# A change to a kernel

A Trainium2 kernel in Tile. Each change is traced through the code before it is run; then its result is given, and at the end why.

## The inputs

From the reference program:

~~~python
D_MODEL = 1024
BATCH = 1
SEQ = 1024
DEPTH = 2
CHUNK = 64
RW_HEAD_DIM = 64
RW_WIDTH = D_MODEL // 2
RW_HEADS = RW_WIDTH // RW_HEAD_DIM
DECAY_LORA = 64
AAA_LORA = 64
AT_HEAD_DIM = 64
AT_WIDTH = D_MODEL // 2
AT_HEADS = AT_WIDTH // AT_HEAD_DIM
LEFT_CHUNKS = 8
BAND_CHUNKS = LEFT_CHUNKS + 1
REL_CLIP = 2 * CHUNK
SG_CHUNK = 128
SG_WIDTH = D_MODEL
SG_GROUPS = 8
SG_GROUP_DIM = SG_WIDTH // SG_GROUPS
SHIFT_WIDTH = 3 * RW_WIDTH + DECAY_LORA + AAA_LORA
EVEN_IN = SHIFT_WIDTH + RW_WIDTH + 4 * AT_WIDTH
EVEN_MIX = RW_WIDTH + AT_WIDTH
ODD_IN = 3 * SG_WIDTH
RMS_EPS = 1e-6
LN_EPS = 1e-5
GN_EPS = 64e-5
NEG_INF = -1e30
kernel_name = "hybrid_rwkv7_chunkattn_gmlp_encoder"
_first_inputs = setup_inputs
_narrow_inputs = setup_inputs
~~~

The reference program's inputs, by name, type and shape:

~~~text
x: float32 [1, 1024, 1024]
norm_g: float32 [2, 1024]
w_in_e: float32 [1, 1024, 4224]
shift_mu: float32 [1, 1664]
rw_w0: float32 [1, 512]
rw_w2: float32 [1, 64, 512]
rw_a0: float32 [1, 512]
rw_a2: float32 [1, 64, 512]
rw_kk: float32 [1, 512]
rw_ka: float32 [1, 512]
rw_rk: float32 [1, 8, 64]
rw_lnx_g: float32 [1, 512]
rw_lnx_b: float32 [1, 512]
att_bias: float32 [1, 8, 257]
w_out_e: float32 [1, 1024, 1024]
w_in_o: float32 [1, 1024, 3072]
sg_ln_g: float32 [1, 1024]
sg_ln_b: float32 [1, 1024]
sg_w: float32 [1, 8, 128, 128]
sg_b: float32 [1, 8, 128]
w_out_o: float32 [1, 1024, 1024]
final_g: float32 [1024]
~~~

## The kernel

This version passes the check below. Parts that the changes do not touch are left out, as marked.

~~~python
from contextlib import ExitStack
import concourse.bass as bass
import concourse.tile as tile
from concourse import bass_utils, mybir
from concourse.masks import make_identity
from concourse._compat import with_exitstack
F32 = mybir.dt.float32
F32R = mybir.dt.float32r
I32 = mybir.dt.int32
BF16 = mybir.dt.bfloat16
AF = mybir.ActivationFunctionType
ALU = mybir.AluOpType
AX = mybir.AxisListType
PSUM = bass.MemoryType.PSUM
DRAM = bass.MemoryType.DRAM
P = 128
T = 1024
D = 1024
KO = 8
NPAIR = 4
C = 64
NPRE = 2
LEAD = 6
PFB = 10
SQB = 2
SLB = 1
SQT = 'bv'
SQTB = 2
VO = 0
YH = 0
YL = 1
XSB = 5
HTB = 3
WP = 0
YP = 1
LATE = 1
NPO = 1
QP = 48
FILLS = [5] * 4 + [3] * 4
QA = 12
QB = [120, 24, 24, 24]
QC = [[8, 8, 8]] * 4
W0SCALE = 0.6065306597126334
def f32(ap):
    return ap.bitcast(F32)
def rsqrt_small(nc, pool, out, v, tag):
    shp = list(v.shape)
    t = pool.tile(shp, F32, tag=tag, name="rsq_t")
    nc.vector.tensor_single_scalar(out.bitcast(I32), v.bitcast(I32), 1, op=ALU.arith_shift_right)
    nc.vector.tensor_scalar(out.bitcast(I32), out.bitcast(I32), -1, 0x5F3759DF, op0=ALU.mult, op1=ALU.add)
    if shp[1] == 1:
        h = pool.tile(shp, F32, tag=tag + "h", name="rsq_h")
        nc.vector.tensor_single_scalar(h, v, -0.5, op=ALU.mult)
    for _ in range(3):
# ... lines 55 to 61 left out
def trunk_kernel(
    ctx, tc, x, norm_g, w_in_e, shift_mu, rw_w0, rw_w2, rw_a0, rw_a2, rw_kk, rw_ka, rw_rk,
    rw_lnx_g, rw_lnx_b, att_bias, w_out_e, w_in_o, sg_ln_g, sg_ln_b, sg_w, sg_b,
    w_out_o, final_g, out, dbg=None,
):
# ... lines 67 to 69 left out
    cp = ctx.enter_context(tc.tile_pool(name="const", bufs=1))
    dr = ctx.enter_context(tc.tile_pool(name="dram", bufs=1, space=DRAM))
    xp = ctx.enter_context(tc.tile_pool(name="xn", bufs=1, side="right"))
    pf_ = ExitStack()
    fl = pf_.enter_context(tc.tile_pool(name="fl", bufs=1, side="right"))
    ident = cp.tile([P, P], F32, name="ident")
    make_identity(nc, ident)
    gmask = cp.tile([P, P], F32, name="gmask")
    nc.vector.memset(gmask, 1.0)
# ... lines 79 to 84 left out
    rows = [
        (norm_g.rearrange("a (r c) -> (a r) c", c=P), 16),
# ... lines 87 to 95 left out
    ]
    nrow = sum(n for _, n in rows)
    pi = ExitStack()
    ca = pi.enter_context(tc.tile_pool(name="ca", bufs=1))
    p0_ = ExitStack()
    p0 = p0_.enter_context(tc.tile_pool(name="p0", bufs=1))
    prow = ca.tile([P, P], F32, name="prow")
    bones = ca.tile([P, P], F32R, name="bones")
    nc.gpsimd.memset(prow, 0.0)
    nc.gpsimd.memset(prow[0:64, 0:64], 1.0)
    nc.gpsimd.memset(prow[64:128, 64:128], 1.0)
    nc.gpsimd.tensor_copy(bones, prow)
    nc.gpsimd.memset(prow, 0.0)
    ones = ca.tile([P, 1], F32, name="ones")
    nc.gpsimd.memset(ones, 1.0)
    smask = ca.tile([P, 8, 64], F32, name="smask")
    nc.gpsimd.memset(smask, 1.0)
    nc.gpsimd.memset(smask[:, :, 0:1], 0.0)
    o = 0
    offs = []
    for ap, n in rows:
        offs.append(o)
        o += n
    def load_params():
        for (ap, n), o in zip(rows, offs):
            nc.sync.dma_start(prow[o:o + n, :], ap)
        w2a2 = p0.tile([P, 512], F32, name="w2a2")
        nc.sync.dma_start(w2a2[0:64, :], rw_w2[0])
        nc.sync.dma_start(w2a2[64:128, :], rw_a2[0])
        lw_ = p0.tile([P, 512], F32R, name="lw_")
        nc.gpsimd.tensor_copy(w2s[0:64], w2a2[0:64])
        nc.gpsimd.tensor_copy(a2s[64:128], w2a2[64:128])
        nc.gpsimd.tensor_tensor(lw_[0:64], w2a2[0:64], f32(w2s[0:64]), op=ALU.subtract)
        nc.gpsimd.tensor_tensor(lw_[64:128], w2a2[64:128], f32(a2s[64:128]), op=ALU.subtract)
        nc.gpsimd.tensor_copy(w2s[64:128], lw_[0:64])
        nc.gpsimd.tensor_copy(a2s[0:64], lw_[64:128])
    par = cp.tile([P, nrow], F32, name="par")
    O_G, O_MU, O_W0, O_A0, O_KK, O_KA, O_RK, O_LG, O_LB, O_SG = offs
    def col(off, j):
        return par[:, off + j:off + j + 1]
    w2s = ca.tile([P, 512], F32R, name="w2s")
    a2s = ca.tile([P, 512], F32R, name="a2s")
    omm = cp.tile([P, 13], F32, name="omm")
    hw0 = cp.tile([P, 4], F32, name="hw0")
    ha0 = cp.tile([P, 4], F32, name="ha0")
    hka = cp.tile([P, 4], F32, name="hka")
    oka = cp.tile([P, 4], F32, name="oka")
    hlg = cp.tile([P, 4], F32, name="hlg")
    hlb = cp.tile([P, 4], F32, name="hlb")
    hsg = cp.tile([P, 8], F32, name="hsg")
    hrk = cp.tile([P, 4], F32, name="hrk")
    def derive():
        nc.vector.tensor_scalar(omm, par[:, O_MU:O_MU + 13], -1.0, 1.0, op0=ALU.mult, op1=ALU.add)
        for dst, off in ((hw0, O_W0), (ha0, O_A0), (hka, O_KA), (hrk, O_RK), (hlg, O_LG), (hlb, O_LB)):
            nc.vector.tensor_single_scalar(dst, par[:, off:off + 4], 0.5, op=ALU.mult)
        nc.vector.tensor_single_scalar(hsg, par[:, O_SG:O_SG + 8], 0.5, op=ALU.mult)
        nc.vector.tensor_scalar(oka, par[:, O_KA:O_KA + 4], -0.5, 1.0, op0=ALU.mult, op1=ALU.add)
    def dtile(name, shape):
        return dr.tile(shape, F32, name=name)
# ... lines 155 to 166 left out
    def load_w(wp, src, c0, n=P, bufs=2, rp=None):
        wh = wp.tile([P, KO, n], F32R, tag="wh", name="wh", bufs=bufs)
        wl = wp.tile([P, KO, n], F32R, tag="wl", name="wl", bufs=bufs)
        src = src[:, c0:c0 + n].rearrange("(k p) c -> p k c", p=P)
        for i in range(2):
            ks = slice(4 * i, 4 * i + 4)
            raw = (rp or wp).tile([P, 4, n], F32, tag="wraw", name="wraw", bufs=2)
            nc.sync.dma_start(raw, src[:, ks])
            nc.scalar.copy(wh[:, ks], raw)
            nc.gpsimd.tensor_tensor(wl[:, ks], raw, f32(wh[:, ks]), op=ALU.subtract)
        return wh, wl
    def run(steps):
        for _ in steps:
            pass
    class Fill:
        def __init__(self):
            self.steps, self.mark, self.fresh = None, None, False
            self.order = mybir.DependencyInfo(mybir.DependencyClass.NoSync, mybir.DependencyReason.SCHED_ONLY)
        def pump(self, n, mark):
            self.mark, self.fresh = mark, True
            for _ in range(n):
                next(self.steps, None)
            self.mark = None
        def __call__(self, inst, start):
            if self.mark is not None and (self.fresh or start):
                tc.add_manual_dep(inst.ins, self.mark.ins.name, self.order, reason="issue order")
                self.fresh = False
    fill = Fill()
    def mm3_steps(ps, ah, al, bh, bl, nk=KO):
        for k in range(nk):
            fill(nc.tensor.matmul(ps, lhsT=ah(k), rhs=bh(k), start=(k == 0), stop=False), k == 0)
            yield
            fill(nc.tensor.matmul(ps, lhsT=ah(k), rhs=bl(k), start=False, stop=False), False)
            yield
            fill(nc.tensor.matmul(ps, lhsT=al(k), rhs=bh(k), start=False, stop=(k == nk - 1)), False)
            if k < nk - 1:
                yield
    def mm3(*args):
        run(mm3_steps(*args))
    xH = xp.tile([P, KO, T], F32R, tag="xH", name="xH")
    xL = xp.tile([P, KO, T], F32R, tag="xL", name="xL")
    pw = ExitStack()
    wp = pw.enter_context(tc.tile_pool(name="wts", bufs=2, side="right"))
    pa = ExitStack()
    ps_acc = pa.enter_context(tc.tile_pool(name="ps_acc", bufs=2, space=PSUM))
    pr = ExitStack()
    ps_m = pr.enter_context(tc.tile_pool(name="ps_m", bufs=2, space=PSUM))
    ps_zy = pr.enter_context(tc.tile_pool(name="ps_zy", bufs=1, space=PSUM))
    ps_u = pr.enter_context(tc.tile_pool(name="ps_u", bufs=1, space=PSUM))
    ps_s = pr.enter_context(tc.tile_pool(name="ps_s", bufs=1, space=PSUM))
    ps_x = pr.enter_context(tc.tile_pool(name="ps_x", bufs=1, space=PSUM))
    def rms_scale(pool, xt, xs):
        ssq = pool.tile([P, 1], F32, tag="ssq", name="ssq", bufs=3)
        rstd = pool.tile([P, 1], F32, tag="rstd", name="rstd", bufs=3)
        sq = xs if xs is not xt else pool.tile([P, D], BF16, tag="junk", name="junk", bufs=2)
        nc.scalar.activation(sq, xt, AF.Square, accum_out=ssq)
        nc.vector.tensor_scalar(ssq, ssq, 1.0 / D, 1e-6, op0=ALU.mult, op1=ALU.add)
        rsqrt_small(nc, pool, rstd, ssq, "rsq0")
        nc.vector.tensor_scalar_mul(xs, xt, rstd)
    def norm_t(psp, tag, xss, goff, xH, xL, hf):
        sl = slice(hf * 512, hf * 512 + 512)
        for c in range(KO):
            pst = psp.tile([P, 4, P], F32, tag=tag, name="pst")
            for i in range(4):
                nc.tensor.transpose(pst[:, i], xss[i][:, c * P:(c + 1) * P], ident)
            pf = pst.rearrange("p a b -> p (a b)")
            nc.scalar.activation(xH[:, c, sl], pf, AF.Copy, scale=col(goff, c))
            nc.vector.scalar_tensor_tensor(
                xL[:, c, sl], pf, col(goff, c), f32(xH[:, c, sl]), op0=ALU.mult, op1=ALU.subtract)
    xt0 = [p0.tile([P, D], F32, tag="xt", name="xt", bufs=8) for _ in range(8)]
    for t in range(4):
        nc.sync.dma_start(xt0[t], x[t * P:(t + 1) * P, :])
    load_params()
    w_lora = load_w(wp, w_in_e[0], 1536)
    for t in range(4, 8):
        nc.sync.dma_start(xt0[t], x[t * P:(t + 1) * P, :])
    psp = ps_zy.tile([P, P], F32, tag="zy", name="psp")
    nc.tensor.transpose(psp, prow, ident)
    nc.vector.tensor_copy(par, psp[:, 0:nrow])
    derive()
    for hf in range(2):
        for xt in xt0[4 * hf:4 * hf + 4]:
            rms_scale(p0, xt, xt)
        norm_t(ps_m, "m", xt0[4 * hf:4 * hf + 4], O_G, xH, xL, hf)
    p0_.close()
    def proj_cm(*args, **kw):
        run(proj_steps(*args, **kw))
    def proj_steps(src, c0, evac, w=None, step=512):
        wh, wl = w or load_w(wp, src, c0)
        for hf in range(2):
            ps = ps_acc.tile([P, 512], F32, tag="acc", name="acc")
            for o in range(0, 512, step):
                sl = slice(hf * 512 + o, hf * 512 + o + step)
                yield from mm3_steps(ps[:, o:o + step], lambda k: wh[:, k, :], lambda k: wl[:, k, :],
                                     lambda k: xH[:, k, sl], lambda k: xL[:, k, sl])
                if o + step < 512:
                    yield
            evac(ps, hf)
            yield
    pcs = cp.tile([P, 16, 4], F32, name="pcs")
    ra = pi.enter_context(tc.tile_pool(name="ra", bufs=2, reuse_waits="tile"))
    def shifted(dsts, j):
        prev = [None]
        def evac(ps, hf):
            tm = ra.tile([P, 513], F32, tag="tm", name="tm", bufs=2)
            nc.scalar.activation(tm[:, 1:513], ps, AF.Copy, scale=col(O_MU, j))
            if hf == 0:
                nc.gpsimd.memset(tm[:, 0:1], 0.0)
            else:
                nc.gpsimd.tensor_copy(tm[:, 0:1], prev[0][:, 512:513])
            prev[0] = tm
            nc.vector.scalar_tensor_tensor(
                dsts[hf], ps, omm[:, j:j + 1], tm[:, 0:512], op0=ALU.mult, op1=ALU.add)
        return evac
    def gate_evac(dst):
        def evac(ps, hf):
            gt = fl.tile([P, 2, 512], F32, tag="gt", name="gt", bufs=2)
            nc.scalar.activation(gt[:, 0], ps, AF.Tanh, scale=0.5)
            nc.vector.scalar_tensor_tensor(gt[:, 1], gt[:, 0], 1.0, ps, op0=ALU.add, op1=ALU.mult)
            nc.sync.dma_start(dst[:, hf * 512:hf * 512 + 512], gt[:, 1])
        return evac
    xw = ra.tile([P, T], F32R, tag="xw", name="xw", bufs=1)
    xa = ra.tile([P, T], F32R, tag="xa", name="xa", bufs=1)
    xl = ra.tile([P, T], F32R, tag="xl", name="xl", bufs=1)
    wad = [ra.tile([P, 512], F32, tag="lw", name="wad", bufs=2) for _ in range(2)]
    sh_wad = shifted(wad, 12)
    def lora_evac(ps, hf):
        sh_wad(ps, hf)
        sl = slice(hf * 512, hf * 512 + 512)
        w, a = wad[hf][0:64], wad[hf][64:128]
        nc.scalar.activation(w, w, AF.Tanh)
        nc.scalar.copy(xw[0:64, sl], w)
        nc.scalar.copy(xa[64:128, sl], a)
        nc.gpsimd.tensor_tensor(xl[0:64, sl], w, f32(xw[0:64, sl]), op=ALU.subtract)
        nc.gpsimd.tensor_tensor(xl[64:128, sl], a, f32(xa[64:128, sl]), op=ALU.subtract)
        nc.gpsimd.tensor_copy(xw[64:128, sl], w)
        nc.gpsimd.tensor_copy(xa[0:64, sl], a)
    proj_cm(w_in_e[0], 1536, lora_evac, w_lora)
    BIG = 1e30
    sk = dr.tile([8, P, 512], F32, name="sk")
    bQ_d = [dr.tile([P, 256], F32, name=f"bQ_d{h}") for h in range(8)]
    bTap = lambda h: bass.AP(sk.tensor, sk.offset + 128 + h * P * 512, [[511, P], [1, 256]])
    def att_tables():
        ab = ra.tile([8, 257], F32, tag="tb", name="ab", bufs=3)
        nc.sync.dma_start(ab, att_bias[0])
        ext = ra.tile([8, 384], F32, tag="tb", name="ext", bufs=3)
        nc.vector.memset(ext, 0.0)
        nc.vector.tensor_scalar(ext[:, 0:257], ab, ab[:, 256:257], -1.0, op0=ALU.subtract, op1=ALU.mult)
        nc.sync.dma_start(sk[:, :, 0:384], ext.unsqueeze(1).to_broadcast([8, P, 384]))
        for h in range(8):
            bt_ = ra.tile([P, 256], F32, tag="tb", name="bt_", bufs=3)
            nc.sync.dma_start(bt_, bTap(h))
            nc.vector.memset(bt_[64:128, 0:64], BIG)
            pt = ps_u.tile([P, 256], F32, tag="uy", name="pt")
            nc.tensor.transpose(pt[:, 128:256], bt_[:, 0:128], ident)
            nc.tensor.transpose(pt[:, 0:128], bt_[:, 128:256], ident)
            bq_ = ra.tile([P, 256], F32, tag="tb", name="bq_", bufs=3)
            nc.scalar.copy(bq_, pt)
            nc.sync.dma_start(bQ_d[h], bq_)
    wT_d = dr.tile([P, 2, 8, P], F32, name="wT_d")
    Rb_d = dr.tile([P, 8, P], F32, name="Rb_d")
    def spatial_tables():
        for g in range(0, 8, 2):
            tb = lambda shape, dt=F32: ra.tile(shape, dt, tag="tb", name="tb", bufs=3)
            sw = tb([P, 2, P])
            nc.sync.dma_start(sw, sg_w[0, g:g + 2].rearrange("g i j -> i g j"))
            pt = ps_u.tile([P, 2, P], F32, tag="uy", name="pt")
            for i in range(2):
                nc.tensor.transpose(pt[:, i], sw[:, i], ident)
            wT = tb([P, 2, P])
            nc.scalar.copy(wT, pt)
# ... lines 338 to 341 left out
            wTl = tb([P, 2, P])
            nc.gpsimd.tensor_tensor(wTl, wT, f32(wTh), op=ALU.subtract)
            nc.sync.dma_start(wT_d[:, 1, g:g + 2], wTl)
            psr = ps_u.tile([1, 2, P], F32, tag="uy", name="psr")
# ... lines 346 to 352 left out
            psR = ps_u.tile([P, 2, P], F32, tag="uy", name="psR")
# ... lines 354 to 357 left out
            nc.sync.dma_start(Rb_d[:, g:g + 2], Rb)
    c3 = lambda t_: t_.rearrange("p (a b) -> p a b", b=64)
    for p in range(NPAIR):
        rT = [ra.tile([P, 512], F32, tag="rT", name="rT", bufs=4) for _ in range(2)]
        kT = [ra.tile([P, 512], F32, tag="kT", name="kT", bufs=4) for _ in range(2)]
        vT = [ra.tile([P, 512], F32, tag="vT", name="vT", bufs=4) for _ in range(2)]
        proj_cm(w_in_e[0], 512 + p * P, shifted(kT, 4 + p))
        proj_cm(w_in_e[0], p * P, shifted(rT, p))
        proj_cm(w_in_e[0], 1024 + p * P, shifted(vT, 8 + p))
        rs = ra.tile([P, T], F32, tag="rs", name="rs", bufs=1)
        for hf in range(2):
            sq = ra.tile([P, 512], F32, tag=SQT, name="sq", bufs=SQTB)
            nc.scalar.activation(sq, kT[hf], AF.Square, scale=col(O_KK, p))
            psn = ps_m.tile([P, 512], F32, tag="m", name="psn")
            sqh = ra.tile([P, 512], F32R, tag="sqh", name="sqh", bufs=SQB)
            nc.scalar.activation(sqh, kT[hf], AF.Square, scale=col(O_KK, p))
            sql = ra.tile([P, 512], F32R, tag="sql", name="sql", bufs=SLB)
            nc.vector.tensor_tensor(sql, sq, f32(sqh), op=ALU.subtract)
            nc.tensor.matmul(psn, lhsT=bones, rhs=sqh, start=True, stop=False)
            nc.tensor.matmul(psn, lhsT=bones, rhs=sql, start=False, stop=True)
            nc.vector.tensor_single_scalar(rs[:, hf * 512:hf * 512 + 512], psn, 1e-24, op=ALU.max)
        nc.scalar.activation(rs, rs, AF.Ln)
        nc.scalar.activation(rs, rs, AF.Exp, scale=-0.5)
        for hf in range(2):
            tsl = slice(hf * 512, hf * 512 + 512)
            psl = slice(p * P, p * P + P)
            r, k, v = rT[hf], kT[hf], vT[hf]
            psw = ps_m.tile([P, 512], F32, tag="m", name="psw")
            nc.tensor.matmul(psw, lhsT=w2s[:, psl], rhs=xw[:, tsl], start=True, stop=False)
            nc.tensor.matmul(psw, lhsT=w2s[0:64, psl], rhs=xl[0:64, tsl], start=False, stop=True)
            lw = ra.tile([P, 512], F32, tag="lw", name="lw", bufs=2)
            nc.scalar.activation(lw, psw, AF.Tanh, scale=0.5, bias=hw0[:, p:p + 1])
            nc.vector.tensor_scalar(lw, lw, -0.5 * W0SCALE, -0.5 * W0SCALE, op0=ALU.mult, op1=ALU.add)
            cs = ra.tile([P, 512], F32, tag="cs", name="cs", bufs=2)
            nc.vector.tensor_tensor_scan(
                cs, smask.rearrange("p a b -> p (a b)"), lw, 0.0, op0=ALU.mult, op1=ALU.add)
            e1 = ra.tile([P, 8, 65], F32, tag="e1", name="e1", bufs=2)
            nc.gpsimd.memset(e1[:, :, 0:1], 1.0)
            nc.scalar.activation(e1[:, :, 1:65], c3(cs), AF.Exp)
            em = ra.tile([P, 512], F32, tag="em", name="em", bufs=2)
            nc.scalar.activation(em, cs, AF.Exp, scale=-1.0)
            nc.gpsimd.tensor_copy(pcs[:, 8 * hf:8 * hf + 8, p], e1[:, :, 64])
            psa = ps_m.tile([P, 512], F32, tag="m", name="psa")
            nc.tensor.matmul(psa, lhsT=a2s[:, psl], rhs=xa[:, tsl], start=True, stop=False)
            nc.tensor.matmul(psa, lhsT=a2s[64:128, psl], rhs=xl[64:128, tsl], start=False, stop=True)
            ta = ra.tile([P, 512], F32, tag="ta", name="ta", bufs=2)
            nc.scalar.activation(ta, psa, AF.Tanh, scale=0.5, bias=ha0[:, p:p + 1])
            km = ra.tile([P, 512], F32, tag="km", name="km", bufs=2)
            nc.vector.tensor_scalar(km, ta, hka[:, p:p + 1], oka[:, p:p + 1], op0=ALU.mult, op1=ALU.add)
            nc.vector.tensor_scalar(ta, ta, 0.5, 0.5, op0=ALU.mult, op1=ALU.add)
            nc.gpsimd.tensor_tensor(km, km, k, op=ALU.mult)
            kn = ra.tile([P, 512], F32, tag="kn", name="kn", bufs=2)
            nc.vector.scalar_tensor_tensor(kn, k, col(O_KK, p), rs[:, tsl], op0=ALU.mult, op1=ALU.mult)
            ar = ra.tile([P, 8, P], F32, tag="ar", name="ar", bufs=2)
            bk = ra.tile([P, 8, P], F32, tag="bk", name="bk", bufs=2)
# ... lines 413 to 421 left out
            kmh = ra.tile([P, 512], F32R, tag="sqh", name="kmh", bufs=SQB)
            nc.scalar.copy(kmh, km)
            kml = ra.tile([P, 512], F32R, tag="sql", name="kml", bufs=SLB)
            nc.gpsimd.tensor_tensor(kml, km, f32(kmh), op=ALU.subtract)
            psb = ps_m.tile([P, 512], F32, tag="m", name="psb")
            nc.tensor.matmul(psb, lhsT=bones, rhs=kmh, start=True, stop=False)
            mark = nc.tensor.matmul(psb, lhsT=bones, rhs=kml, start=False, stop=True)
            b_ = ra.tile([P, 512], F32, tag="bv", name="bv", bufs=2)
# ... lines 430 to 432 left out
            psv = ps_m.tile([P, 512], F32, tag="m", name="psv")
            for i in range(4):
                nc.tensor.transpose(psv[:, i * P:(i + 1) * P], v[:, i * P:(i + 1) * P], ident)
            vt = ra.tile([P, 4, P], F32, tag="vt", name="vt", bufs=2)
            nc.scalar.copy(vt.rearrange("p a b -> p (a b)"), psv)
# ... lines 438 to 445 left out
    re_ = pe.enter_context(tc.tile_pool(name="re", bufs=1, reuse_waits="tile"))
    rb = p2.enter_context(tc.tile_pool(name="rb", bufs=1, side="right", reuse_waits="tile"))
    quart = [dict() for _ in range(4)]
    Sst = [rb.tile([P, 4, P], F32, name=f"S{i}") for i in range(2)]
    for i in range(2):
        nc.gpsimd.memset(Sst[i], 0.0)
    def stage_a(q):
# ... lines 453 to 456 left out
        def rest(cg, bk, g, bt, uv):
            c0 = 4 * q + 2 * cg
            for i in range(2):
                nc.gpsimd.tensor_tensor(
                    bk[:, :, i, :], bk[:, :, i, :], pcs[:, c0 + i, :].unsqueeze(2).to_broadcast([P, 4, P]), op=ALU.mult)
            for pj in range(2):
                pst = ps_m.tile([P, 4, P], F32, tag="m", name="pst")
                for j in range(2):
                    for i in range(2):
                        nc.tensor.transpose(pst[:, 2 * j + i], bk[:, 2 * pj + j, i, :], ident)
                nc.scalar.copy(bt[:, 2 * pj:2 * pj + 2].rearrange("p j i t -> p (j i) t"), pst)
                psk = ps_m.tile([64, 2, 2, P], F32, tag="m", name="psk")
                for i in range(2):
                    for j in range(2):
                        for h in range(2):
                            hs = slice(64 * h, 64 * h + 64)
                            nc.tensor.matmul(psk[:, i, j, hs], lhsT=g[64:128, 2 * pj + j, i, h, 0:64],
                                             rhs=uv[64:128, i, 2 * pj + j, hs], start=True, stop=True)
                nc.scalar.copy(uv[0:64, :, 2 * pj:2 * pj + 2, :], psk)
        for cg in range(2):
            o = 4 * q + 2 * cg
            uv = rq.tile([P, 2, 4, P], F32, tag="uv", name="uv", bufs=2)
            ar = rq.tile([P, 4, 2, P], F32, tag="ar", name="ar", bufs=2)
            bk = (rb if q == 0 and cg else re_).tile(
# ... lines 481 to 486 left out
            g = rq.tile([P, 4, 2, 2, P], F32, tag="G", name="G", bufs=2)
            bt = rq.tile([P, 4, 2, P], F32, tag="bt", name="bt", bufs=2)
            for pj in range(2):
                psg = [ps_m.tile([P, 4, P], F32, tag="m", name=f"psg{h}") for h in range(2)]
# ... lines 491 to 509 left out
    def stage_b(q):
        d = quart[q]
        nd = dr.tile([2, 32, 32, 32], F32, tag="nd", name="nd", bufs=2)
        nd2 = dr.tile([2, 32, 32, 32], F32, tag="nd2", name="nd2", bufs=2)
# ... lines 514 to 518 left out
        nb = re_.tile([P, 32, 32], F32, tag="nb", name="nb", bufs=1)
# ... lines 520 to 522 left out
        nq = re_.tile([P, 16, 32], F32, tag="nq", name="nq", bufs=1)
# ... lines 524 to 526 left out
        tmp = re_.tile([P, 128], F32, tag="nbt", name="nbt", bufs=1)
# ... lines 528 to 543 left out
        nt = re_.tile([96, 2, 16, 32], F32, tag="nt", name="nt", bufs=1)
        xs = re_.tile([96, 512], F32, tag="nq", name="xs", bufs=1)
# ... lines 546 to 548 left out
        psx = ps_x.tile([96, 512], F32, tag="x", name="psx")
# ... lines 550 to 555 left out
        psx2 = ps_x.tile([96, 512], F32, tag="x", name="psx2")
# ... lines 557 to 564 left out
    def stage_c(q):
        d = quart[q]
        yt = [rb.tile([P, 512], F32, tag="yt", name="yt", bufs=2) for _ in range(2)]
        d["yt"] = yt
        ph = [(p, h, slice(64 * h, 64 * h + 64)) for p in range(NPAIR) for h in range(2)]
        for c in range(4):
# ... lines 571 to 575 left out
            zy = ps_zy.tile([P, 4, P], F32, tag="zy", name="zy")
# ... lines 577 to 580 left out
            z = rb.tile([64, 4, P], F32, tag="z", name="z", bufs=1)
# ... lines 582 to 584 left out
            uy = ps_u.tile([P, 4, P], F32, tag="uy", name="uy")
# ... lines 586 to 590 left out
            ss = ps_s.tile([P, 4, 64], F32, tag="ss", name="ss")
# ... lines 592 to 603 left out
    def stage_d(q):
        for a in range(2):
            yt = quart[q]["yt"][a]
            y3 = yt.rearrange("p (h n) -> p h n", n=64)
            st = rb.tile([P, 8], F32, tag="st", name="st", bufs=2)
            nc.vector.reduce_sum(st, y3, axis=AX.X)
            nc.vector.tensor_single_scalar(st, st, 1.0 / 64, op=ALU.mult)
            cen = rb.tile([P, 8, 64], F32, tag="cen", name="cen", bufs=2)
            nc.gpsimd.tensor_tensor(cen, y3, st.unsqueeze(2).to_broadcast([P, 8, 64]), op=ALU.subtract)
            sq = rb.tile([P, 8, 64], F32, tag="cen", name="sq", bufs=2)
            nc.scalar.activation(sq, cen, AF.Square)
            vr = rb.tile([P, 8], F32, tag="vr", name="vr", bufs=2)
            nc.vector.reduce_sum(vr, sq, axis=AX.X)
            nc.vector.tensor_scalar(vr, vr, 1.0 / 64, 64e-5, op0=ALU.mult, op1=ALU.add)
            rg = rb.tile([P, 8], F32, tag="rg", name="rg", bufs=2)
# ... lines 619 to 623 left out
            psy = ps_x.tile([P, 4, P], F32, tag="x", name="psy")
            for p in range(NPAIR):
                nc.tensor.transpose(psy[:, p], c4[:, p], ident)
            bg = rb.tile([P, 4, 2, P], F32, tag="bg", name="bg", bufs=1)
# ... lines 628 to 634 left out
    def split_evac(dst, scale, o):
        def evac(ps, hf):
            hl = fl.tile([P, 2, 512], F32R, tag="gt", name="hl", bufs=2)
            nc.scalar.activation(hl[:, o], ps, AF.Copy, scale=scale)
            nc.vector.scalar_tensor_tensor(hl[:, 1 - o], ps, scale, f32(hl[:, o]), op0=ALU.mult, op1=ALU.subtract)
            nc.sync.dma_start(dst[:, :, hf * 512:hf * 512 + 512].rearrange("x p t -> p x t"), f32(hl))
        return evac
    def vb_evac(p):
        def evac(ps, hf):
            vs = fl.tile([P, 512], F32, tag="gt", name="vs", bufs=2)
            nc.scalar.activation(vs, ps, AF.Copy, scale=0.5)
            pv = ps_acc.tile([P, 4, 2, 64], F32, tag="acc", name="pv")
            for i in range(4):
                nc.tensor.transpose(pv[:, i].rearrange("p h d -> p (h d)"), vs[:, i * P:(i + 1) * P], ident)
            vv = fl.tile([P, 4, 2, 2, 64], F32R, tag="gt", name="vv", bufs=2)
            nc.scalar.copy(vv[:, :, :, 0], pv)
            nc.vector.tensor_tensor(vv[:, :, :, 1], pv, f32(vv[:, :, :, 0]), op=ALU.subtract)
            nc.sync.dma_start(
                vb_d[p][hf * 512:hf * 512 + 512].rearrange("(a t) h x d -> t a (h x d)", t=P),
                f32(vv).rearrange("p a h x d -> p a (h x d)"))
        return evac
    def att_steps(p, step=512):
        for c0, evac, in ((2176, split_evac(q_d[p], -0.125, 1)),
                          (2688, split_evac(k_d[p], 1.0, 0)),
                          (3200, vb_evac(p)), (3712, gate_evac(gb_d[p]))):
            yield from proj_steps(w_in_e[0], c0 + p * P, evac, step=step)
    ready = set()
    def early_steps():
        for p in range(NPAIR):
            yield from att_steps(p)
            ready.add(p)
# ... lines 666 to 681 left out
    al = pb.enter_context(tc.tile_pool(name="al", bufs=1, reuse_waits="tile"))
    heads = [dict() for _ in range(8)]
    def att_load(h):
        d = heads[h]
        p, hs = h // 2, slice(64 * (h % 2), 64 * (h % 2) + 64)
        bQ = al.tile([P, 256], F32, tag="bQ", name="bQ", bufs=2)
        T1q = al.tile([64, T], F32R, tag="T1q", name="T1q", bufs=2)
        T2q = al.tile([P, T], F32R, tag="T2q", name="T2q", bufs=2)
        T1k = al.tile([64, T], F32R, tag="T1k", name="T1k", bufs=2)
        T2k = al.tile([P, T], F32R, tag="T2k", name="T2k", bufs=2)
# ... lines 692 to 696 left out
        mr = al.tile([P, 2, 8], F32, tag="mr", name="mr", bufs=2)
        sm = al.tile([P, 2, 8], F32, tag="sm", name="sm", bufs=2)
        fm = al.tile([P, 8], F32, tag="fm", name="fm", bufs=2)
        vb = al.tile([P, 8, P], F32R, tag="vb", name="vb", bufs=2)
# ... lines 701 to 712 left out
    at = pb.enter_context(tc.tile_pool(name="at", bufs=1, reuse_waits="tile"))
    pq = ExitStack()
    ps_t = pq.enter_context(tc.tile_pool(name="ps_t", bufs=6 - NPO, space=PSUM, reuse_waits="tile"))
    ps_po = pq.enter_context(tc.tile_pool(name="ps_po", bufs=NPO, space=PSUM, reuse_waits="tile"))
    late = []
    def sums_row(d, mr, sm, half_):
        sl = slice(4 * half_, 4 * half_ + 4)
        nc.vector.tensor_tensor(sm[:, 0, sl], sm[:, 0, sl], sm[:, 1, sl], op=ALU.add)
        nc.vector.reciprocal(mr[:, 1, sl], sm[:, 0, sl])
        pt = ps_t.tile([4, P], F32, tag="s", name="ptm")
        nc.tensor.transpose(pt, mr[:, 1, sl], ident)
        rr = at.tile([4, P], F32, tag="rr", name="rr", bufs=2)
        nc.vector.tensor_copy(rr, pt)
        rd = dr.tile([4 * P], F32, tag="rd", name="rd", bufs=6)
        nc.sync.dma_start(rd.rearrange("(j c) -> j c", c=P), rr)
        d["rd"].append(rd)
    def att_a(h):
# ... lines 730 to 737 left out
        def scores(dst, qs, ks):
            nc.tensor.matmul(dst, lhsT=T1q[:, qs], rhs=T1k[:, ks], start=True, stop=False)
            nc.tensor.matmul(dst, lhsT=T2q[:, qs], rhs=T2k[:, ks], start=False, stop=True)
        for j in range(8):
# ... lines 742 to 744 left out
            pf = at.tile([P, 640], F32, tag="pf", name="pf", bufs=PFB)
# ... lines 746 to 748 left out
            if one:
                sc = ps_t.tile([P, 512], F32, tag="s", name="sc")
                sf, sn = sc[:, 0:nf], sc[:, nf:nf + nw]
                scores(sc[:, 0:nf + nw], qs, slice(f0 * P, (j + 1) * P))
            if nf:
                if not one:
                    sf = ps_t.tile([P, 384], F32, tag="s", name="sf")
# ... lines 756 to 759 left out
            if not one:
                sn = ps_t.tile([P, 256], F32, tag="s", name="sn")
# ... lines 762 to 777 left out
    def att_b(h):
# ... lines 779 to 781 left out
        if hh == 0:
            d["yb"] = [at.tile([P, 512], F32, tag="yb", name="yb", bufs=3) for _ in range(2)]
        for half_ in range(2):
# ... lines 785 to 787 left out
            po = ps_po.tile([P, 512], F32, tag="po", name="po")
            groups = [[0], [1, 3], [2]] if half_ == 0 else [[4], [3], [2, 0], [1, 6], [5, 7]]
            for n, grp in enumerate(groups):
                st = ps_t.tile([P, 512], F32, tag="s", name="st")
                ph = at.tile([P, 512], F32R, tag="ph", name="ph", bufs=3)
                pl = at.tile([P, 512], F32R, tag="pl", name="pl", bufs=3)
                o, outs = 0, []
                for kb in grp:
                    lo, hi = max(kb, q0), min(kb + 4, q0 + 3)
                    outs.append((kb, slice(o, o + (hi + 1 - lo) * P), slice((lo - q0) * P, (hi + 1 - q0) * P)))
                    for j in range(lo, hi + 1):
                        k0 = (kb - max(0, j - 4)) * P
                        nc.tensor.transpose(st[:, o:o + P], pfs[j][:, k0:k0 + P], ident)
                        o += P
                nc.scalar.copy(ph[:, 0:o], st[:, 0:o])
                nc.vector.tensor_tensor(pl[:, 0:o], st[:, 0:o], f32(ph[:, 0:o]), op=ALU.subtract)
                for i, (kb, is_, os_) in enumerate(outs):
                    nc.tensor.matmul(po[:, os_], lhsT=vb[:, kb], rhs=ph[:, is_], start=(n == 0), stop=False)
# ... lines 806 to 808 left out
                if h == 7 and late and half_ == 1:
                    sums_row(*late.pop())
                yield last
            lo_ = at.tile([64, 512], F32, tag="lo", name="lo", bufs=1)
            nc.scalar.copy(lo_, po[64:128, :])
            nc.vector.tensor_tensor(yb[64 * hh:64 * hh + 64, :], po[0:64, :], lo_, op=ALU.add)
            if hh == 1:
                gb = at.tile([P, 512], F32, tag="gb", name="gb", bufs=2)
                nc.sync.dma_start(gb, gb_d[p][:, tok])
                rc = at.tile([P, 512], F32, tag="rc", name="rc", bufs=2)
# ... lines 819 to 827 left out
    def place_wout(*pools):
        return ([t_[:, k] for t_ in pools[0::2] for k in range(t_.shape[1])],
                [t_[:, k] for t_ in pools[1::2] for k in range(t_.shape[1])])
    def load_wout(pool, src, k, hi=nc.scalar.copy, lo=None):
        raw = pool.tile([P, D], F32, tag="wraw", name="wraw", bufs=2)
        nc.sync.dma_start(raw, src[k * P:(k + 1) * P, :])
        hi(WH[k], raw)
        (lo or (nc.vector if k % 2 else nc.gpsimd)).tensor_tensor(WL[k], raw, f32(WH[k]), op=ALU.subtract)
    def out_steps(t, ps_o, src, k0, parts, resid, ht, hp, hi=nc.scalar.copy, lo=nc.vector):
        tok = slice(t * P, t * P + P)
        yh, yl = [], []
        k1 = 0
        for i, nk in enumerate(parts):
            raw = op.tile([P, nk, P], F32, tag=f"yraw{i}", name="yraw", bufs=2)
            nc.sync.dma_start(raw, src[k1:k1 + nk, :, tok].rearrange("k p c -> p k c"))
            h_ = op.tile([P, nk, P], F32R, tag=f"yh{i}", name="yh", bufs=2)
            l_ = op.tile([P, nk, P], F32R, tag=f"yl{i}", name="yl", bufs=2)
            hi(h_, raw)
            lo.tensor_tensor(l_, raw, f32(h_), op=ALU.subtract)
            yh += [h_[:, k] for k in range(nk)]
            yl += [l_[:, k] for k in range(nk)]
            k1 += nk
        for n in range(2):
            ns = slice(512 * n, 512 * n + 512)
            xt = hp.tile([P, 512], F32, tag="res", name="res", bufs=2)
            nc.sync.dma_start(xt, resid(t)[:, ns])
            ps = ps_o.tile([P, 512], F32, tag="acc", name="acc")
            yield from mm3_steps(ps, lambda k: yh[k], lambda k: yl[k],
                                 lambda k: WH[k0 + k][:, ns], lambda k: WL[k0 + k][:, ns], k1)
            ht[n] = xt if ht[n] is None else ht[n]
            nc.vector.tensor_tensor(ht[n], ps, xt, op=ALU.add)
            yield
    def out_proj(*args):
        run(out_steps(*args))
    po_ = ExitStack()
    def fill_steps():
        nonlocal WH, WL, op
        yield from early
        pw.close()
        pf_.close()
        WH, WL = place_wout(xp.tile([P, KO, D], F32R, tag="xH", name="WH"),
                            xp.tile([P, KO, D], F32R, tag="xL", name="WL"))
        op = po_.enter_context(tc.tile_pool(name="op", bufs=1, side="right"))
# ... lines 871 to 874 left out
        for t in range(8):
            ht = [None, None]
            yield from out_steps(t, ps_acc, ya_d, 0, [4], lambda t: x[t * P:(t + 1) * P, :], ht, op, *yeng)
            for n in range(2):
                nc.sync.dma_start(hp_d[t][:, 512 * n:512 * n + 512], ht[n])
            if t < 4:
                load_wout(op, w_out_e[0], 4 + t, *weng)
    WH = WL = op = None
    fill.steps = fill_steps()
    a_steps = (None for h in range(8) for _ in att_a(h))
    for _ in range(LEAD):
        next(a_steps)
        fill.pump(QA, mark0)
    for h in range(8):
        for inst in att_b(h):
            fill.pump(FILLS[h], inst)
            next(a_steps, None)
    run(fill.steps)
    po_.close()
    pq.close()
# ... lines 895 to 898 left out
    xp2 = pc_.enter_context(tc.tile_pool(name="xn2", bufs=1, reuse_waits="tile"))
    xH2 = xp2.tile([P, KO, T], F32R, name="xH2")
    xL2 = xp2.tile([P, KO, T], F32R, name="xL2")
    lp = ctx.enter_context(tc.tile_pool(name="lp", bufs=1, side="right", reuse_waits="tile"))
    wpv = ExitStack()
    wvs = [wpv.enter_context(tc.tile_pool(name="wv0", bufs=2, side="right", reuse_waits="tile"))]
    wv = [load_w(wvs[0], w_in_o[0], 1024, n=256, bufs=1)]
    pl_ = ExitStack()
    ps_v = pl_.enter_context(tc.tile_pool(name="ps_v", bufs=4, space=PSUM, side="right", reuse_waits="tile"))
    with tc.tile_pool(name="oh", bufs=1, reuse_waits="tile") as oh, \
            tc.tile_pool(name="oy", bufs=1, reuse_waits="tile") as op, \
            tc.tile_pool(name="ps_ot", bufs=2, space=PSUM, reuse_waits="tile") as ps_ot:
        xss = []
        for t in range(8):
            ht = oh.tile([P, D], F32, tag="ht", name="ht", bufs=HTB)
            out_proj(t, ps_acc, yb_d, 4, [4], lambda t: hp_d[t], [ht[:, 0:512], ht[:, 512:1024]], op,
                     nc.gpsimd.tensor_copy if YH else nc.scalar.copy, nc.gpsimd if YL else nc.vector)
            nc.sync.dma_start(h_d[t], ht)
            xss.append(oh.tile([P, D], F32, tag="xs", name="xs", bufs=XSB))
            rms_scale(oh, ht, xss[t])
            if t % 4 == 3:
                norm_t(ps_ot, "m", xss[t - 3:], O_G + 8, xH2, xL2, t // 4)
    pa.close()
    y2_d = dr.tile([KO, P, T], F32, name="y2_d")
    v8t = xp.tile([P, 8, D], F32, tag="xH", name="v8t")
    misc = xp.tile([P, 6, 8, P], F32R, tag="xL", name="misc")
    nc.sync.dma_start(f32(misc[:, 4:6]), wT_d)
    wvs.append(wpv.enter_context(tc.tile_pool(name="wv1", bufs=2, side="right", reuse_waits="tile")))
    v8 = [v8t[:, t, :] for t in range(8)]
    sv = lp.tile([P, 4, 8], F32, name="sv")
    for c2 in range(2):
        ws = [wv.pop() if wv else load_w(wvs[i], w_in_o[0], 1024 + 256 * (2 * c2 + i), n=256, bufs=1, rp=wvs[0])
              for i in range(2)]
        for i, t4 in ([(0, 0), (0, 1), (1, 0), (1, 1)] if VO else [(0, 0), (1, 0), (0, 1), (1, 1)]):
            if True:
                cb = 2 * c2 + i
                wh, wl = ws[i]
                for t in range(4 * t4, 4 * t4 + 4):
                    ts_ = slice(t * P, t * P + P)
                    ps = ps_v.tile([P, 256], F32, tag="acc", name="accv")
                    mm3(ps, lambda k: xH2[:, k, ts_], lambda k: xL2[:, k, ts_],
                        lambda k: wh[:, k, :], lambda k: wl[:, k, :])
                    nc.scalar.activation(v8[t][:, 256 * cb:256 * cb + 256], ps, AF.Gelu_apprx_tanh,
                                         accum_out=sv[:, cb, t:t + 1])
    wpv.close()
    lq = ctx.enter_context(tc.tile_pool(name="lq", bufs=1, side="right", reuse_waits="tile"))
    Rb = lq.tile([P, 8, P], F32, name="Rb")
    nc.sync.dma_start(Rb, Rb_d)
    wo = ctx.enter_context(tc.tile_pool(name="wo", bufs=1, side="right", reuse_waits="tile"))
    pu_ = ExitStack()
    wp = pu_.enter_context(tc.tile_pool(name="wts4", bufs=2, reuse_waits="tile"))
    ps_m = pl_.enter_context(tc.tile_pool(name="ps_m1", bufs=2, space=PSUM, reuse_waits="tile"))
    Wpre = [wo.tile([P, NPRE, D], F32R, name=n) for n in ("WHp", "WLp")]
    mu = lp.tile([P, 8], F32, name="mu")
# ... lines 953 to 956 left out
    va = lp.tile([P, 8], F32, name="va")
    for t in range(8):
        junk = lq.tile([P, D], mybir.dt.bfloat16, tag="junk", name="junk", bufs=1)
        nc.scalar.activation(junk, v8[t], AF.Square, bias=mu[:, t:t + 1], accum_out=va[:, t:t + 1])
    nc.vector.tensor_scalar(va, va, 1.0 / D, 1e-5, op0=ALU.mult, op1=ALU.add)
    vr = lp.tile([P, 8], F32, name="vr")
# ... lines 963 to 965 left out
    for g in range(8):
        wu = load_w(wp, w_in_o[0], 128 * g)
        wg = load_w(wp, w_in_o[0], 2048 + 128 * g)
        vh, vl = misc[:, 2 * (g % 2)], misc[:, 2 * (g % 2) + 1]
        vg = v8t[:, :, g * P:(g + 1) * P]
        nc.scalar.copy(vh, vg)
        nc.gpsimd.tensor_tensor(vl, vg, f32(vh), op=ALU.subtract)
        for hf in range(2):
            sl = slice(hf * 512, hf * 512 + 512)
            pu = ps_v.tile([P, 512], F32, tag="acc", name="accu")
            mm3(pu, lambda k: wu[0][:, k], lambda k: wu[1][:, k],
                lambda k: xH2[:, k, sl], lambda k: xL2[:, k, sl])
            y = lq.tile([P, 512], F32, tag="y", name="y", bufs=2)
            nc.scalar.activation(y, pu, AF.Gelu_apprx_tanh)
            pg = ps_v.tile([P, 512], F32, tag="acc", name="accg")
            mm3(pg, lambda k: wg[0][:, k], lambda k: wg[1][:, k],
                lambda k: xH2[:, k, sl], lambda k: xL2[:, k, sl])
            th = lq.tile([P, 512], F32, tag="th", name="th", bufs=2)
            nc.scalar.activation(th, pg, AF.Tanh, scale=0.5)
            nc.vector.scalar_tensor_tensor(th, th, 1.0, pg, op0=ALU.add, op1=ALU.mult)
            nc.gpsimd.tensor_tensor(y, y, th, op=ALU.mult)
            psv = ps_m.tile([P, 4, 2, P], F32, tag="m", name="psv")
# ... lines 988 to 991 left out
            s_ = lq.tile([P, 4, P], F32, tag="s_", name="s_", bufs=2)
# ... lines 993 to 996 left out
            nc.vector.tensor_tensor(y, y, s_.rearrange("p a b -> p (a b)"), op=ALU.mult)
            nc.sync.dma_start(y2_d[g][:, sl], y)
        if g == 4:
            WH, WL = place_wout(*Wpre)
# ... lines 1001 to 1005 left out
    WH, WL = place_wout(*Wpre, xp.tile([P, KO, D], F32R, tag="xH", name="WH")[:, 0:KO - NPRE],
                        xp.tile([P, KO, D], F32R, tag="xL", name="WL")[:, 0:KO - NPRE])
    with tc.tile_pool(name="op1", bufs=1, reuse_waits="tile") as op, \
            tc.tile_pool(name="ps_o1", bufs=6, space=PSUM, reuse_waits="tile") as ps_o:
        fg = op.tile([P, D], F32, name="fg")
# ... lines 1011 to 1013 left out
        for t in range(8):
            ht = op.tile([P, D], F32, tag="ht", name="ht", bufs=4)
            out_proj(t, ps_o, y2_d, 0, [6, 2], lambda t: h_d[t], [ht[:, 0:512], ht[:, 512:1024]], op)
            ssq = op.tile([P, 1], F32, tag="ssq", name="ssq", bufs=2)
            junk = op.tile([P, D], BF16, tag="junk", name="junk", bufs=2)
            nc.scalar.activation(junk, ht, AF.Square, accum_out=ssq)
            nc.vector.tensor_scalar(ssq, ssq, 1.0 / D, 1e-6, op0=ALU.mult, op1=ALU.add)
            rstd = op.tile([P, 1], F32, tag="rstd", name="rstd", bufs=2)
# ... lines 1022 to 1024 left out
_INS = ['x', 'norm_g', 'w_in_e', 'shift_mu', 'rw_w0', 'rw_w2', 'rw_a0', 'rw_a2', 'rw_kk', 'rw_ka', 'rw_rk',
        'rw_lnx_g', 'rw_lnx_b', 'att_bias', 'w_out_e', 'w_in_o', 'sg_ln_g', 'sg_ln_b', 'sg_w', 'sg_b', 'w_out_o', 'final_g']
_OUTS = [((1, 1024, 1024), 'float32')]
def kernel(**inputs):
    import numpy as _np
    import concourse.bacc as _bacc
    import concourse.tile as _tile
    from concourse import mybir as _mybir
    from concourse.bass_utils import run_bass_kernel_spmd as _run
    nc = _bacc.Bacc("TRN2", target_bir_lowering=False, num_devices=1)
    arrays, args = {}, []
    for name in _INS:
# ... lines 1037 to 1040 left out
        args.append(nc.dram_tensor(f"in_{name}_dram", a.shape, _mybir.dt.from_np(a.dtype), kind="ExternalInput").ap())
    for i, (shape, dtype) in enumerate(_OUTS):
        dt = _mybir.dt.from_np(_np.dtype(dtype))
        args.append(nc.dram_tensor(f"out_{i}_dram", shape, dt, kind="ExternalOutput").ap())
# ... lines 1045 to 1050 left out
~~~

## The check

Each version is built for the chip and then run in the instruction-level simulator with its race detector on. The run must end, and the outputs must be finite and agree with the reference within bounds. A version can fail by a data race, a semaphore race, a deadlock, NaN or inf, wrong values, a read of memory that it has not written, or a refusal by the build. The simulator fills memory that was never written with NaN and refuses most reads of bytes that still belong to an earlier tile. Tile gives a tile its slot at its first write; tiles of one tag take their slots in the order in which the code first writes them, while other ready work may be reordered; a deadlock over slots is found when the kernel is built.

## Change 1, to the kernel above

~~~diff
--- before.py
+++ after.py
@@ -83,7 +83,6 @@
                 out=blk, in_=blk, compare_op=ALU.is_ge, fill=0.0,
                 base=-1 if q == 0 else 0, pattern=[[1, 64]], channel_multiplier=-1)
     rows = [
-        (norm_g.rearrange("a (r c) -> (a r) c", c=P), 16),
         (shift_mu.rearrange("a (r c) -> (a r) c", c=P), 13),
         (rw_w0.rearrange("a (r c) -> (a r) c", c=P), 4),
         (rw_a0.rearrange("a (r c) -> (a r) c", c=P), 4),
@@ -130,7 +129,8 @@
         nc.gpsimd.tensor_copy(w2s[64:128], lw_[0:64])
         nc.gpsimd.tensor_copy(a2s[0:64], lw_[64:128])
     par = cp.tile([P, nrow], F32, name="par")
-    O_G, O_MU, O_W0, O_A0, O_KK, O_KA, O_RK, O_LG, O_LB, O_SG = offs
+    O_MU, O_W0, O_A0, O_KK, O_KA, O_RK, O_LG, O_LB, O_SG = offs
+    gcol = cp.tile([P, 16], F32, name="gcol")
     def col(off, j):
         return par[:, off + j:off + j + 1]
     w2s = ca.tile([P, 512], F32R, name="w2s")
@@ -230,39 +230,49 @@
             for i in range(4):
                 nc.tensor.transpose(pst[:, i], xss[i][:, c * P:(c + 1) * P], ident)
             pf = pst.rearrange("p a b -> p (a b)")
-            nc.scalar.activation(xH[:, c, sl], pf, AF.Copy, scale=col(goff, c))
+            nc.scalar.activation(xH[:, c, sl], pf, AF.Copy, scale=gcol[:, goff + c:goff + c + 1])
             nc.vector.scalar_tensor_tensor(
-                xL[:, c, sl], pf, col(goff, c), f32(xH[:, c, sl]), op0=ALU.mult, op1=ALU.subtract)
+                xL[:, c, sl], pf, gcol[:, goff + c:goff + c + 1], f32(xH[:, c, sl]), op0=ALU.mult, op1=ALU.subtract)
     xt0 = [p0.tile([P, D], F32, tag="xt", name="xt", bufs=8) for _ in range(8)]
+    grow = p0.tile([16, P], F32, name="grow")
+    nc.sync.dma_start(grow, norm_g.rearrange("a (r c) -> (a r) c", c=P))
     for t in range(4):
         nc.sync.dma_start(xt0[t], x[t * P:(t + 1) * P, :])
-    load_params()
     w_lora = load_w(wp, w_in_e[0], 1536)
     for t in range(4, 8):
         nc.sync.dma_start(xt0[t], x[t * P:(t + 1) * P, :])
-    psp = ps_zy.tile([P, P], F32, tag="zy", name="psp")
-    nc.tensor.transpose(psp, prow, ident)
-    nc.vector.tensor_copy(par, psp[:, 0:nrow])
-    derive()
+    w_k0 = load_w(wp, w_in_e[0], 512)
+    load_params()
+    psg_ = ps_zy.tile([P, 16], F32, tag="zy", name="psg_")
+    nc.tensor.transpose(psg_, grow, ident[0:16, 0:16])
+    nc.vector.tensor_copy(gcol, psg_)
     for hf in range(2):
         for xt in xt0[4 * hf:4 * hf + 4]:
             rms_scale(p0, xt, xt)
-        norm_t(ps_m, "m", xt0[4 * hf:4 * hf + 4], O_G, xH, xL, hf)
+        norm_t(ps_m, "m", xt0[4 * hf:4 * hf + 4], 0, xH, xL, hf)
+        if hf == 0:
+            psp = ps_zy.tile([P, P], F32, tag="zy", name="psp")
+            nc.tensor.transpose(psp, prow, ident)
+            nc.vector.tensor_copy(par, psp[:, 0:nrow])
+            derive()
     p0_.close()
     def proj_cm(*args, **kw):
         run(proj_steps(*args, **kw))
     def proj_steps(src, c0, evac, w=None, step=512):
-        wh, wl = w or load_w(wp, src, c0)
+        w = w or load_w(wp, src, c0)
         for hf in range(2):
-            ps = ps_acc.tile([P, 512], F32, tag="acc", name="acc")
-            for o in range(0, 512, step):
-                sl = slice(hf * 512 + o, hf * 512 + o + step)
-                yield from mm3_steps(ps[:, o:o + step], lambda k: wh[:, k, :], lambda k: wl[:, k, :],
-                                     lambda k: xH[:, k, sl], lambda k: xL[:, k, sl])
-                if o + step < 512:
-                    yield
-            evac(ps, hf)
-            yield
+            yield from half_steps(w, hf, evac, step)
+    def half_steps(w, hf, evac, step=512):
+        wh, wl = w
+        ps = ps_acc.tile([P, 512], F32, tag="acc", name="acc")
+        for o in range(0, 512, step):
+            sl = slice(hf * 512 + o, hf * 512 + o + step)
+            yield from mm3_steps(ps[:, o:o + step], lambda k: wh[:, k, :], lambda k: wl[:, k, :],
+                                 lambda k: xH[:, k, sl], lambda k: xL[:, k, sl])
+            if o + step < 512:
+                yield
+        evac(ps, hf)
+        yield
     pcs = cp.tile([P, 16, 4], F32, name="pcs")
     ra = pi.enter_context(tc.tile_pool(name="ra", bufs=2, reuse_waits="tile"))
     def shifted(dsts, j):
@@ -272,9 +282,10 @@
             nc.scalar.activation(tm[:, 1:513], ps, AF.Copy, scale=col(O_MU, j))
             if hf == 0:
                 nc.gpsimd.memset(tm[:, 0:1], 0.0)
+                prev[0] = ra.tile([P, 1], F32, tag="pv", name="pv", bufs=2)
+                nc.gpsimd.tensor_copy(prev[0], tm[:, 512:513])
             else:
-                nc.gpsimd.tensor_copy(tm[:, 0:1], prev[0][:, 512:513])
-            prev[0] = tm
+                nc.gpsimd.tensor_copy(tm[:, 0:1], prev[0])
             nc.vector.scalar_tensor_tensor(
                 dsts[hf], ps, omm[:, j:j + 1], tm[:, 0:512], op0=ALU.mult, op1=ALU.add)
         return evac
@@ -301,7 +312,12 @@
         nc.gpsimd.tensor_tensor(xl[64:128, sl], a, f32(xa[64:128, sl]), op=ALU.subtract)
         nc.gpsimd.tensor_copy(xw[64:128, sl], w)
         nc.gpsimd.tensor_copy(xa[0:64, sl], a)
-    proj_cm(w_in_e[0], 1536, lora_evac, w_lora)
+    new_half = lambda tag: ra.tile([P, 512], F32, tag=tag, name=tag, bufs=4)
+    kT = [new_half("kT") for _ in range(2)]
+    sh_k = shifted(kT, 4)
+    for hf in range(2):
+        run(half_steps(w_lora, hf, lora_evac))
+        run(half_steps(w_k0, hf, sh_k))
     BIG = 1e30
     sk = dr.tile([8, P, 512], F32, name="sk")
     bQ_d = [dr.tile([P, 256], F32, name=f"bQ_d{h}") for h in range(8)]
@@ -358,10 +374,10 @@
             nc.sync.dma_start(Rb_d[:, g:g + 2], Rb)
     c3 = lambda t_: t_.rearrange("p (a b) -> p a b", b=64)
     for p in range(NPAIR):
-        rT = [ra.tile([P, 512], F32, tag="rT", name="rT", bufs=4) for _ in range(2)]
-        kT = [ra.tile([P, 512], F32, tag="kT", name="kT", bufs=4) for _ in range(2)]
-        vT = [ra.tile([P, 512], F32, tag="vT", name="vT", bufs=4) for _ in range(2)]
-        proj_cm(w_in_e[0], 512 + p * P, shifted(kT, 4 + p))
+        rT, vT = ([new_half(tag) for _ in range(2)] for tag in ("rT", "vT"))
+        if p > 0:
+            kT = [new_half("kT") for _ in range(2)]
+            proj_cm(w_in_e[0], 512 + p * P, shifted(kT, 4 + p))
         proj_cm(w_in_e[0], p * P, shifted(rT, p))
         proj_cm(w_in_e[0], 1024 + p * P, shifted(vT, 8 + p))
         rs = ra.tile([P, T], F32, tag="rs", name="rs", bufs=1)
@@ -917,7 +933,7 @@
             xss.append(oh.tile([P, D], F32, tag="xs", name="xs", bufs=XSB))
             rms_scale(oh, ht, xss[t])
             if t % 4 == 3:
-                norm_t(ps_ot, "m", xss[t - 3:], O_G + 8, xH2, xL2, t // 4)
+                norm_t(ps_ot, "m", xss[t - 3:], 8, xH2, xL2, t // 4)
     pa.close()
     y2_d = dr.tile([KO, P, T], F32, name="y2_d")
     v8t = xp.tile([P, 8, D], F32, tag="xH", name="v8t")
~~~

### Trace

1. The hunks, in order.
 - `rows` loses the 16-row `norm_g` entry.
 - `O_G` goes from the unpack, and `gcol` [P,16] joins pool `const`.
 - `norm_t` scales by `gcol[:, goff + c:goff + c + 1]`.
 - `grow` [16,P] joins `p0`, with a DMA ahead of the x loads. `w_k0 = load_w(...)` is added and `load_params()` moves after it. `psg_` takes PSUM tag `zy`, and `psp`, `par` and `derive()` move into the `hf == 0` pass.
 - `half_steps` is split out of `proj_steps`.
 - `shifted` keeps the carry in `pv` [P,1], two slots, in place of the whole `tm`.
 - The LoRA projection and pair 0's k projection alternate by halves. `new_half` creates kT, rT and vT, and pair 0 skips its k projection.
 - The second `norm_t` gets 8 in place of `O_G + 8`.

2. Do the parameter offsets still agree? The unpack shows ten names before and nine after. The first entry of `rows` was `norm_g` and the first name was `O_G`, so both lose their head and the pairing holds. `shift_mu` has 13 rows and now starts at 0. The old count is 16+13+7·4+8 = 65, reading the left-out entries by the widths that `derive` uses and `rw_kk` by its shape [1, 512], and the new count is 49. `par` is [P, nrow] and `psp[:, 0:nrow]` follows. `prow` was zeroed by `nc.gpsimd.memset(prow, 0.0)`, so its unused rows enter the transpose as zeros and not as NaN. No printed `O_G` remains.

3. Does `gcol` hold the right numbers? `norm_g` viewed as `(a r) c` with c=128 gives 16 rows, row 8a+r. `nc.tensor.transpose(psg_, grow, ident[0:16, 0:16])` has K=16, stationary [16,128], moving [16,16], output [128,16]. Those shapes agree, and a corner of an identity is an identity. All 16×128 elements of `grow` come from its DMA. Column goff+c is then weight block c of layer 0 for goff=0, and of layer 1 for goff=8; the last index is 15, inside 16. The output goes to PSUM at partition 0, 64 bytes in one bank, and `nc.vector.tensor_copy(gcol, psg_)` reads one PSUM input on Vector, which is legal. The scale operands are SBUF [P,1], also legal. `gcol` sits in `cp`, so it survives to the second `norm_t`.

4. `zy` has one slot, and now two tiles before the recurrence. `psg_` is written first, then read by the copy to `gcol`; `psp` is first written later in code. Could `psp` block `psg_`? `psg_` waits only on `grow` and `ident`. `psp` waits on the copy and on `prow`. `norm_t` half 0 between them uses tag `m`, and its readers need `gcol`, which needs only `psg_`. No cycle appears.

5. Is there a slot cycle in the loads? In `wts`, `wh` and `wl` have two slots each: `w_lora` takes one and `w_k0` the other. `wraw` has two slots and now four users: lora i=0, lora i=1, k i=0, k i=1. The third waits for `nc.scalar.copy(wh[:, ks], raw)` and the gpsimd subtract of the first. Neither depends on anything queued behind the waiting DMA. The x loads for t=4..7 and `load_params` come after on the sync queue and are not needed by those copies. The next `load_w`, for rT of pair 0 (the k one is skipped), wants `w_lora`'s slot; its last reader is the lora half-1 matmul set, issued earlier in code. That closes.

6. Is anything from `par` read before it is written? The reads are `col(O_MU, j)` and `omm` in `shifted`, `hw0` and the others per pair. All are created after the `hf` loop. `derive()` is called inside the first pass, after the copy to `par`. `w2s` and `a2s` are defined before the moved `load_params()` call, and their first matmul use is in the pair loop. `w2a2` and `lw_` belong to `p0`, and `load_params` is still ahead of `p0_.close()`. Tile tracks these tile accesses, so `ra` landing on those bytes waits for the gpsimd readers.

7. The interleaving, by hand.
 - Lora hf=0: `tm` slot 0, `pv` slot 0 from `tm[:, 512:513]`, `wad[0]`.
 - k hf=0: `tm` slot 1, `pv` slot 1, kT[0].
 - Lora hf=1: `tm` slot 0 once its stt and `pv` copy are done; column 0 from `pv` slot 0.
 - k hf=1: `tm` slot 1, column 0 from `pv` slot 1.
 - rT of pair 0, hf=0: `pv` slot 0, whose reader was lora hf=1, already earlier.

 Each `shifted` call has its own `prev` list, so the carries do not mix. Had `prev` still held `tm`, lora hf=1 would have needed the slot holding its own carry; the line `nc.gpsimd.tensor_copy(prev[0], tm[:, 512:513])` closes that. Element 512 is column 511 of the half scaled by mu, the same value as before. The column-0 memset and the read of column 512 touch different bytes.

8. PSUM `acc` has two slots: lora0, k0, lora1, k1 alternate, each released by its evac. Each half's first matmul has start=True, k=0, over the whole 512 columns, and the last has stop at k=7. Two open groups never share a bank. Yields: `half_steps` yields at the same points as the old body, and `load_w` still runs on the first `next`, so the pumped fill count is unchanged. The lambdas read `wh` and `wl` local to `half_steps`; `sl` is consumed before the next `o`.

9. Do the kT slots hold? The tag has four: pair 0 takes two, pair 1 two, and pair 2 takes pair 0's after its reads. Pair 0's index 4 equals the old 4+p, and column 512 equals 512+p·P. The generator `([new_half(tag) for _ in range(2)] for tag in ("rT", "vT"))` unpacks to two lists. `kT` is bound before the loop and rebound for p>0. The largest kT value needed at once is four halves, as before.

10. Space, at the `ra` phase, with 32-byte padding.
 - Right side: xH+xL 65536, `gt` 8192, weights 20480, together 94208.
 - Printed `ra` tags: tm 4160, xw/xa/xl 12288, lw 4096, tb 4608, r/k/v 24576, rs 4096, bv 4096, sqh 4096, sql 2048, cs 4096, e1 4160, em+ta+km+kn 16384, ar+bk 16384, vt 4096, together 109184.
 - `ca`: 7200. `const`: about 1900.

 The old sum is about 212492 against about 212,800. The change adds gcol 64 and pv 64 and shrinks par from 288 to 224: net +64, about 212556, leaving about 280 bytes. Unseen tiles could alter this total; the printed lines fit. In the `p0` phase, `grow` adds 512 to roughly 37 KiB, far below the later peak.

11. Left-out parts: lines 87 to 95 and parts of the attention, stage and table code are unseen, and no outcome is drawn from them. The riskiest new access is lora half 1's carry read after `tm` recycles, closed by the separate `pv` copy. Second is the tight SBUF sum, which the 64-byte growth appears to leave intact. Order, indices, shapes and slots all closed, so the forecast is that the version builds and gives the reference values.

Verdict before the run: it passes the check (chance of passing: 86 in 100).

### Result

The version passed the check.

## Why change 1 passed

A near version deadlocked:

~~~text
DeadlockException: Deadlock detected!
Tile e1_1232 (needed by I-1233, InstMemset from kernel.py::411) is waiting for a slot of tag 'e1' (without tag= or offset=, a tile's tag is its name) of pool 'ra' (bufs=2); all of that tag's slots are held by e1_813, e1_867.
Tile tm_591 (needed by I-593, InstTensorCopy from kernel.py::287) is waiting for a slot of tag 'tm' (without tag= or offset=, a tile's tag is its name) of pool 'ra' (bufs=2); all of that tag's slots are held by tm_526, tm_562.
[cut]
~~~

From that version to this one:

~~~diff
--- before.py
+++ after.py
@@ -23,5 +23,4 @@
 LEAD = 6
 PFB = 10
-TMB = 2
 SQB = 2
 SLB = 1
@@ -280,11 +279,12 @@
         prev = [None]
         def evac(ps, hf):
-            tm = ra.tile([P, 513], F32, tag="tm", name="tm", bufs=TMB)
+            tm = ra.tile([P, 513], F32, tag="tm", name="tm", bufs=2)
             nc.scalar.activation(tm[:, 1:513], ps, AF.Copy, scale=col(O_MU, j))
             if hf == 0:
                 nc.gpsimd.memset(tm[:, 0:1], 0.0)
+                prev[0] = ra.tile([P, 1], F32, tag="pv", name="pv", bufs=2)
+                nc.gpsimd.tensor_copy(prev[0], tm[:, 512:513])
             else:
-                nc.gpsimd.tensor_copy(tm[:, 0:1], prev[0][:, 512:513])
-            prev[0] = tm
+                nc.gpsimd.tensor_copy(tm[:, 0:1], prev[0])
             nc.vector.scalar_tensor_tensor(
                 dsts[hf], ps, omm[:, j:j + 1], tm[:, 0:512], op0=ALU.mult, op1=ALU.add)
~~~

It could most easily have broken where the LoRA and pair 0 k projections alternate by halves: `run(half_steps(w_lora, hf, lora_evac))`, then `run(half_steps(w_k0, hf, sh_k))`. Both evacuations use tag `tm`, which has two slots. After hf=0, the LoRA tile holds one and the k tile the other, and each last column is still wanted at hf=1.

The near version kept the carry inside `tm` and read it with `nc.gpsimd.tensor_copy(tm[:, 0:1], prev[0][:, 512:513])`. The third tile needs a slot before that copy can write, while the copy is the last reader of the first tile. The message fits: `tm_591`, needed by I-593, an `InstTensorCopy`, waits with `tm_526` and `tm_562` holding the tag. They are likely the LoRA and k tiles of hf=0. The `e1` wait is likely a consequence, since pair work stands behind it.

Here `nc.gpsimd.tensor_copy(prev[0], tm[:, 512:513])` moves the column to `pv` in the hf=0 evacuation, so `tm` no longer has a reader in a later half. `pv` has two slots for the two open carries. The rule fits the message and the slot rule given with the check: a slot is freed only after its tile's last use, here the carry copy, and tiles of a tag are served in the order in which the code first writes them.

On a chip. No chip run of this version is shown, and a pass in the simulator leaves that open.

The trace in hindsight. The forecast was right. Step 7 decided it: it ran the four halves over the two `tm` slots and named the fault that the near version's message shows, a tile needing the slot that holds its own carry. Two details were false, and neither touched the verdict. Step 5 puts the x loads for t=4..7 behind the waiting `w_k0` DMA, but the code issues them before `w_k0 = load_w(...)`; only `load_params()` comes after it, and the x loads do not wait on the `wraw` slots. Step 10 gives `p0` roughly 37 KiB, but `rms_scale(p0, xt, xt)` also allocates `junk` there, 4096 bytes in two slots, so it is a little over 40 KiB before `grow`, still far below the later peak. Recounted: `rows` goes from 65 to 49; the right side is 94208 bytes and the printed `ra` tags 109184; with `ca` at 7200 and `const` near 1900 the sum is about 212492, and the change adds 64. The pass settles the doubt about space that step 10 left open over unprinted tiles, and the offsets that step 2 took in part from unprinted `rows` entries and the widths in `derive`. It also settles the `zy`, `wraw` and `acc` slot orders of steps 4, 5 and 8 for this build.

To carry over. When two streams that share a rotating tag are interleaved and each carries a value from one tile to its next, count the tiles still to be read when the next one needs a slot. If they fill the tag, check that the carry was copied out before that point.
